# A change to a kernel

A Trainium2 kernel in raw Bass. Each change is traced through the code before it is run; then its result is given, and at the end why.

## The inputs

From the reference program:

~~~python
D_MODEL = 1024
BATCH = 1
SEQ = 256
DEPTH = 1
N_MIXERS = 2
EPS = 1e-5
CONV_WIDTH = 31
CONF_INNER = D_MODEL
SSM_EXPAND = 2
D_INNER = SSM_EXPAND * D_MODEL
SSM_HEAD_DIM = 64
SSM_HEADS = D_INNER // SSM_HEAD_DIM
SSM_GROUPS = 8
SSM_STATE = 128
SSM_CONV = 4
SSD_CHUNK = 128
SSM_CONV_DIM = D_INNER + 2 * SSM_GROUPS * SSM_STATE
SSM_IN_WIDTH = 2 * D_INNER + 2 * SSM_GROUPS * SSM_STATE + SSM_HEADS
N_EXPERTS = 32
TOP_K = 4
D_FF = D_MODEL
SWIGLU_LIMIT = 7.0
SWIGLU_ALPHA = 1.702
MOE_BLOCK = 256
kernel_name = 'hybrid_conformer_mamba2_moe_adaln'
~~~

The reference program's inputs, by name, type and shape:

~~~text
x: float32 [1, 256, 1024]
c: float32 [1, 1024]
ada_w: float32 [1, 1024, 6144]
ada_b: float32 [1, 6144]
mix_norm_g: float32 [1, 1024]
ffn_norm_g: float32 [1, 1024]
conf_pw1_w: float32 [1, 1024, 2048]
conf_pw1_b: float32 [1, 2048]
conf_dw_w: float32 [1, 31, 1024]
conf_dw_b: float32 [1, 1024]
conf_ln_g: float32 [1, 1024]
conf_ln_b: float32 [1, 1024]
conf_pw2_w: float32 [1, 1024, 1024]
conf_pw2_b: float32 [1, 1024]
ssm_in_w: float32 [0, 1024, 6176]
ssm_conv_w: float32 [0, 4, 4096]
ssm_conv_b: float32 [0, 4096]
ssm_dt_bias: float32 [0, 32]
ssm_a_log: float32 [0, 32]
ssm_d: float32 [0, 32]
ssm_norm_g: float32 [0, 2048]
ssm_out_w: float32 [0, 2048, 1024]
router_w: float32 [1, 1024, 32]
router_b: float32 [1, 32]
exp_w1: float32 [1, 32, 1024, 2048]
exp_b1: float32 [1, 32, 2048]
exp_w2: float32 [1, 32, 1024, 1024]
exp_b2: float32 [1, 32, 1024]
final_norm_g: float32 [1024]
~~~

## The kernel

This version passes the check below. Parts that the changes do not touch are left out, as marked.

~~~python
from contextlib import ExitStack
import concourse.bass as bass
from concourse import mybir
F32 = mybir.dt.float32
BF16 = mybir.dt.bfloat16
I32 = mybir.dt.int32
U32 = mybir.dt.uint32
ALU = mybir.AluOpType
ACT = mybir.ActivationFunctionType
AX = mybir.AxisListType
P = 128
EPS = 1e-5
LIMIT = 7.0
ALPHA = 1.702
TOP_K = 4
SMALL = 32
MIDDLE = 64
WIDE = 128
RING = 12
UNROLL = 2
SHIFTS = 4
PE_STEPS = 6
BLK = 32
def build_trunk(nc, x, c, ada_w, ada_b, mix_g, ffn_g, pw1_w, pw1_b, dw_w, dw_b, ln_g, ln_b,
                pw2_w, pw2_b, router_w, router_b, exp_w1, exp_b1, exp_w2, exp_b2, final_g, out):
    T, D = x.shape[1], x.shape[2]
    E = router_w.shape[2]
    F = exp_w2.shape[2]
    TAPS = dw_w.shape[1]
    PAD = TAPS - 1
    KT = D // P
    TT = T // P
# ... lines 33 to 40 stand in the diff
    number = {what: n for n, what in enumerate(stream)}
# ... lines 42 to 44 left out
    with ctx:
        def sb(name, shape, dt=F32):
            return ctx.enter_context(nc.sbuf_tensor(name, shape, dt))
        def sem(name):
            return ctx.enter_context(nc.semaphore(name))
# ... lines 50 to 52 left out
        hT = sb("hT", [P, KT, T])
        h2 = hT[:, :, :].rearrange("p k s -> p (k s)").rearrange("p (t d) -> p t d", t=TT)
        acc = sb("acc", [P, TT, D])
        STEPS = (TAPS + SHIFTS - 1) // SHIFTS
        NB = P // BLK
# ... lines 58 to 60 left out
        UB = 8
# ... lines 62 to 64 left out
        hsplit = arena[:, 0:3 * TT * D // 2].bitcast(BF16).rearrange("p (t a d) -> p a t d", a=3, t=TT)
        scratch = sb("scratch", [P, KT, T])
# ... lines 67 to 73 stand in the diff
        onehotT = sb("onehotT", [P, 2, TT, P])
# ... lines 75 to 83 stand in the diff
        xg = sb("xg", [P, 2, KT, WIDE])
        xgflat = xg[:, :, :, :].rearrange("p a k s -> p (a k s)")
        dwrow = xgflat[:, 0:2 * P].rearrange("p (h j c) -> p h j c", h=2, j=SHIFTS)
# ... lines 87 to 93 stand in the diff
        dwcol = sb("dwcol", [P, KT, LATE])
# ... lines 95 to 97 left out
        modrow = [actT[:, 4 * n:4 * n + 4, :].rearrange("p q c -> p (q c)") for n in range(2)]
        ysb = sb("ysb", [P, 2, H])
# ... lines 100 to 110 stand in the diff
        rstd2 = sb("rstd2", [P, TT])
# ... lines 112 to 114 left out
        b2f = sb("b2f", [P, H])
        g2half = sb("g2half", [P, H])
        pw2b_row = g2half[0:64, :]
# ... lines 118 to 126 stand in the diff
        before = sb("before", [P, P], BF16)
# ... lines 128 to 132 left out
        logit = sb("logit", [P, TT, E])
# ... lines 134 to 161 left out
        onehot_bf = sb("onehot_bf", [P, 2, TT, WIDE], BF16)
# ... lines 163 to 172 left out
        bank = [ctx.enter_context(nc.psum_tensor(f"bank{n}", [P, 512], F32)) for n in range(8)]
        S_PS = [bank[6:8], bank[4:6]]
        s_x, s_c, s_vec, s_dw, s_b1 = sem("x_in"), sem("c_in"), sem("vec_in"), sem("dw_in"), sem("b1_in")
        s_rw, s_ab, s_b2, s_fng, s_out = sem("rw_in"), sem("ada_rows_in"), sem("b2_in"), sem("fng_in"), sem("out_done")
        s_rows1, s_rows2 = sem("rows_of_g1_spread"), sem("rows_of_g2_spread")
        landed = [sem(f"landed{n}") for n in range(RING)]
        used = sem("chunks_used")
# ... lines 180 to 192 stand in the diff
            ("conv_ready", "conv_squared", "sums_ready", "mean_squared", "variance_ready"))
        s_cent, s_silu, s_eye = sem("centred"), sem("silu_ready"), sem("eye_ready")
# ... lines 195 to 202 stand in the diff
            ("h_lo", "gate_ready", "gate_turned", "gateT_ready", "b2_rows_zeroed"))
        dve = sem("vector_steps")
        pool_s = sem("gpsimd_steps")
        sel_ready, xg_done, xg_ready, oT_done, oT_ready = (sem(n) for n in
            ("select_ready", "gathered", "xg_ready", "onehot_turned", "onehotT_ready"))
        g_clamped, sig_ready, act_ready, aT_done, aT_ready = (sem(n) for n in
            ("g_clamped", "sigmoid_ready", "act_ready", "act_turned", "actT_ready"))
        y_ready, sc_done, acc_done, u_clamped, mid_act = (sem(n) for n in
# ... lines 211 to 215 left out
        C0, MG, PB1, DB, LG, LB, AB, VECS = 0, 8, 16, 32, 40, 48, 56, 72
        def w_slot(n):
            return ring[:, n % RING, :]
        def chunk_in(n):
            return landed[n % RING], 16 * (n // RING + 1)
# ... lines 221 to 223 left out
        SIZES = [(MIDDLE, WIDE), (SMALL, MIDDLE)]
# ... lines 225 to 227 left out
        def either(eng, is_wide, sizes, emit):
            with eng.If(is_wide > 0):
                emit(sizes[1])
            with eng.Else():
                emit(sizes[0])
# ... lines 233 to 239 left out
        def _(sp):
            sp.dma_start(acc[:, :, :], x[0].rearrange("(t p) d -> p t d", p=P)).then_inc(s_x, 16)
            pw1_v = pw1_w[0].rearrange("(k p) (h n) -> p h k n", p=P, h=2)
            for n, (what, k) in enumerate(stream):
# ... lines 244 to 246 left out
                if what == "ada":
                    src = ada_w[0, (k % KT) * P:(k % KT + 1) * P, k // KT * 2048:(k // KT + 1) * 2048]
                elif what == "pw1":
                    dst = dst.rearrange("p (h k n) -> p h k n", h=2, k=KT)
                    src = pw1_v[:, :, :, k * P:(k + 1) * P]
# ... lines 252 to 260 stand in the diff
                    sp.dma_start(rb_row[:, :], router_b[0].partition_broadcast(P)).then_inc(s_rw, 16)
                    sp.dma_start(b1f, exp_b1[0]).then_inc(s_b1, 16)
                    for g in range(2):
                        for j in range(4):
                            at = (g + 1) * 2 * D + j * H
# ... lines 266 to 302 left out
        def _(pool):
            n = [0]
            def step(ins):
                n[0] += 1
                ins.then_inc(pool_s, 1)
# ... lines 308 to 314 left out
            pool.affine_select(out=before[:, :], in_=before[:, :], compare_op=ALU.is_gt, fill=0.0,
                               base=0, pattern=[[1, P]], channel_multiplier=-1).then_inc(s_const, 1)
# ... lines 317 to 325 left out
            pool.memset(ushift, 0.0).then_inc(s_pad, 1)
# ... lines 327 to 338 stand in the diff
        def _(a):
            n = [0]
            def step(ins):
                n[0] += 1
                ins.then_inc(act_s, 1)
                return n[0]
# ... lines 345 to 356 left out
            for t in range(TT):
                a.activation(flat[:, t * D:(t + 1) * D], acc[:, t, :], ACT.Square,
                             accum_out=ssq[:, t:t + 1]).then_inc(s_sq, 1)
            a.wait_ge(s_const_v, 1)
            a.wait_ge(s_sq, TT)
# ... lines 362 to 369 stand in the diff
                    a.dma_start(dwrow[16 * q:16 * q + 16, h, :, :],
# ... lines 371 to 380 stand in the diff
                    a.wait_ge(p_taps, t - 1)
# ... lines 382 to 389 left out
                a.activation(csq[:, t % 2, :], conv[:, t, :], ACT.Square).then_inc(s_csq, 1)
# ... lines 391 to 398 stand in the diff
                             bias=vcol[:, PB1 + 8 + t:PB1 + 9 + t]).then_inc(s_glu, 1)
# ... lines 400 to 418 left out
            def squared(t, r):
                a.wait_ge(s_x2, 2 * t + r + 1)
                a.activation(stat if r else glu[:, :, :].rearrange("p b s -> p (b s)"), acc[:, t, r * H:(r + 1) * H], ACT.Square,
                             accum_out=ssq2[:, t, r:r + 1]).then_inc(s_sq2, 1)
            def rooted(t):
                a.wait_ge(s_base, t + 1)
# ... lines 425 to 437 stand in the diff
                a.activation(hsplit[:, 0, t, r * H:(r + 1) * H], h2[:, t, r * H:(r + 1) * H], ACT.Copy).then_inc(s_hi, 1)
            def mid(t, r):
                a.wait_ge(s_rest, 2 * t + r + 1)
                a.activation(hsplit[:, 1, t, r * H:(r + 1) * H], h2[:, t, r * H:(r + 1) * H], ACT.Copy).then_inc(s_mid, 1)
# ... lines 442 to 463 stand in the diff
                             accum_out=psum4[:, t:t + 1]).then_inc(s_prob, 1)
            def xg_out(cnt, b, m):
                a.wait_ge(xg_done, cnt)
                if m == WIDE:
                    a.activation(xg[:, b, 0:4, :], bank[4][:, :].rearrange("p (k s) -> p k s", k=4), ACT.Copy)
                    a.activation(xg[:, b, 4:8, :], bank[5][:, :].rearrange("p (k s) -> p k s", k=4),
                                 ACT.Copy).then_inc(xg_ready, 1)
                else:
                    a.activation(xg[:, b, :, 0:m], bank[4][:, 0:KT * m].rearrange("p (k s) -> p k s", k=KT),
                                 ACT.Copy).then_inc(xg_ready, 1)
# ... lines 474 to 483 left out
            def actT_out(i2, m):
                q = KT * m // WIDE // 2
                for h in range(2):
                    a.wait_ge(aT_done, i2 + (h + 1))
                    a.activation(actT[:, q * h:q * h + q, :],
                                 bank[5 - h][:, 0:q * P].rearrange("p (q s) -> p q s", q=q),
                                 ACT.Copy).then_inc(aT_ready, 1)
            def item(it, j, ws):
# ... lines 492 to 494 left out
                oT_out(i + (j + 2), 1 - j)
# ... lines 496 to 503 stand in the diff
                for j in range(UNROLL):
# ... lines 505 to 525 left out
        def _(v):
            n = [0]
            def step(ins):
                n[0] += 1
                ins.then_inc(dve, 1)
                return n[0]
            def link(ins):
                v.wait_ge(dve, step(ins))
# ... lines 534 to 550 left out
            v.wait_ge(dve, n[0])
# ... lines 552 to 559 stand in the diff
            link(v.reciprocal(frstd[:, :], fin[:, :]))
            for t in range(TT):
                v.tensor_scalar(diag[:, t, :], ident[:, :], frstd[:, t:t + 1], None, ALU.mult).then_inc(s_diag, 1)
            def rstd_out(k):
                v.wait_ge(s_root, k)
                v.reciprocal(rstd, root).then_inc(s_rstd, 1)
                v.wait_ge(s_rstd, k)
            def over_tiles(ap, k):
# ... lines 568 to 599 stand in the diff
                if t >= 2:
                    v.wait_ge(p_taps, t - 1)
                at = NB * (t % 4)
# ... lines 603 to 641 left out
            def sums(t):
                v.wait_ge(s_conv, t + 1)
                v.wait_ge(s_csq, t + 1)
                if t == 0:
                    v.tensor_copy(stat[:, 0:T], conv[:, 0, :])
                    v.tensor_copy(stat[:, T:2 * T], csq[:, 0, :]).then_inc(s_stat, 1)
                else:
                    v.wait_ge(s_stat, t)
                    v.tensor_tensor(stat[:, 0:T], stat[:, 0:T], conv[:, t, :], ALU.add)
# ... lines 651 to 660 stand in the diff
                if t + 1 < KT:
# ... lines 662 to 681 left out
            v.wait_ge(used, number["ada", 2 * KT - 1] + 1)
            v.tensor_tensor(modrow[0], bank[6][:, :], ada_rows[0], ALU.add).then_inc(s_row, 1)
            v.wait_ge(s_cent, 4)
# ... lines 685 to 691 stand in the diff
            link(v.tensor_tensor(modrow[1], bank[7][:, :], ada_rows[1], ALU.add))
            v.scalar_tensor_tensor(out=modrow[1][0:64, :], in0=modrow[1][0:64, :], scalar=1.0, in1=ffng_row[:, :],
# ... lines 694 to 716 stand in the diff
                return step(v.tensor_tensor(h2[:, t, half(r)], bank[1 + 2 * t + r][:, :], g1_row[:, half(r)], ALU.mult))
            def residual(t, r, done):
                v.wait_ge(dve, done)
                v.tensor_tensor(acc[:, t, half(r)], acc[:, t, half(r)], h2[:, t, half(r)], ALU.add).then_inc(s_x2, 1)
            def scaled(t, r):
                v.wait_ge(s_x2, 2 * t + r + 1)
                step(v.tensor_tensor(h2[:, t, half(r)], acc[:, t, half(r)], a2_row[:, half(r)], ALU.mult))
            def base(t):
                v.wait_ge(s_sq2, 2 * t + 1)
                v.tensor_scalar(base2[:, t:t + 1], ssq2[:, t, 0:1], 1.0 / D, EPS, ALU.mult, ALU.add).then_inc(s_base, 1)
# ... lines 727 to 729 left out
            def modulated(t, r):
                v.scalar_tensor_tensor(out=h2[:, t, half(r)], in0=h2[:, t, half(r)], scalar=rstd2[:, t:t + 1],
# ... lines 732 to 737 stand in the diff
                v.wait_ge(s_mid, 2 * t + r + 1)
                v.tensor_tensor(hsplit[:, 2, t, half(r)], h2[:, t, half(r)], hsplit[:, 1, t, half(r)],
# ... lines 740 to 748 stand in the diff
                v.tensor_scalar(negm[:, t:t + 1], top[:, t, 0:1], -1.0, None, ALU.mult).then_inc(s_negm, 1)
# ... lines 750 to 756 left out
# ... lines 757 to 781 stand in the diff
# ... lines 782 to 784 left out
# ... lines 785 to 798 stand in the diff
# ... lines 799 to 804 left out
                v.tensor_copy(bias_of[:, b, 0:m], bsel[:, bass.ds(e, 1)].to_broadcast([3 * E, m])
# ... lines 806 to 820 stand in the diff
                step(v.tensor_scalar(gatek[:, t, :], prob[:, t, :], rp4[:, t:t + 1], None, ALU.mult))
# ... lines 822 to 826 left out
            link(v.tensor_reduce(gate[:, :, 1:E + 1], gates4[:, :, :, :].rearrange("p t k e -> p t e k"), AX.X,
                                 ALU.add))
# ... lines 829 to 836 stand in the diff
                    ins = v.scalar_tensor_tensor(out=acc[:, t, r * H:(r + 1) * H], in0=S_PS[t][r][:, :],
# ... lines 838 to 885 left out
            for where, ranks, most_rows in ((slice(3, E + 1, 6), slice(THIRD, 2 * THIRD), MIDDLE),
# ... lines 887 to 891 left out
                step(v.tensor_copy(nexte[0:1, slice(where.start - 1, E, where.step)], ranked_e[0:1, ranks]))
# ... lines 893 to 898 stand in the diff
                                        op0=ALU.mult, op1=ALU.add))
# ... lines 900 to 903 left out
# ... lines 904 to 909 stand in the diff
                v.tensor_copy(bsel[:, E + 1:E + 2], bsel[:, bass.ds(e + 1, 1)]).then_inc(s_xcol, 1)
# ... lines 911 to 954 left out
            v.scalar_tensor_tensor(out=acc[:, 1, :], in0=acc[:, 1, :], scalar=frstd[:, 1:2], in1=fng,
                                   op0=ALU.mult, op1=ALU.mult).then_inc(s_fin2, 1)
        @block.tensor
        def _(pe):
            mm, tr = pe.matmul, pe.transpose
# ... lines 960 to 983 stand in the diff
                    ins = mm(bank[3 + k // 2][:, (k % 2) * T + t * P:(k % 2) * T + (t + 1) * P],
                             acc[:, t, k * P:(k + 1) * P], diag[:, t, :], start=True, stop=True)
# ... lines 986 to 1018 stand in the diff
            for k in range(KT):
# ... lines 1020 to 1034 stand in the diff
                pe.wait_ge(s_sa, t + 1)
                if t >= 2:
                    pe.wait_ge(s_conv, t - 1)
                for q in range(PE_STEPS):
                    for g in range(NB):
                        ins = mm(bank[3 + t % 2][BLK * g:BLK * g + BLK, 0:T], taps_w[:, t % 2, q, g, :],
# ... lines 1041 to 1060 stand in the diff
            ada(KT + 2)
            ada(KT + 3)
            pe.wait_ge(s_stat, KT)
            mm(bank[5][:, :], mean_of[:, :], stat, start=True, stop=True).then_inc(p_st, 1)
# ... lines 1065 to 1068 left out
            def pw2(t, r, k):
# ... lines 1070 to 1122 stand in the diff
            pos = bank[0]
# ... lines 1124 to 1127 left out
            mm(pos[:, 2 * E:3 * E], ones_bf[:, :], mask_bf[:, 1, :], start=False, stop=True).then_inc(p_pos, 1)
# ... lines 1129 to 1132 left out
            def gather(b, m):
                per = 512 // m
                for k in range(KT):
                    for part in range(3):
                        for t in range(TT):
# ... lines 1138 to 1143 stand in the diff
                    for r in range(2):
# ... lines 1145 to 1167 left out
            def down(i, i2, m):
# ... lines 1169 to 1176 left out
                for f in range(KT):
# ... lines 1178 to 1187 left out
                    if f % 2:
                        ins.then_inc(used, 1)
            def class_at(at):
                return pe.value_load(wide[0:1, bass.ds(at, 1)], min_val=0, max_val=1)
# ... lines 1192 to 1207 stand in the diff
                either(pe, prev, SIZES[1 - j], lambda m: scatter(1 - b, m))
# ... lines 1209 to 1214 stand in the diff
                either(pe, cur, SIZES[j], lambda m: down(i, i2, m))
                return after
# ... lines 1217 to 1225 stand in the diff
            ins.then_inc(p_gT, 1)
# ... lines 1227 to 1272 left out
~~~

## The check

Each version is built for the chip and then run in the instruction-level simulator with its race detector on. The run must end, and the outputs must be finite and agree with the reference within bounds. A version can fail by a data race, a semaphore race, a deadlock, NaN or inf, wrong values, a read of memory that it has not written, or a refusal by the build. The simulator fills memory that was never written with NaN and refuses most reads of bytes that still belong to an earlier tile.

## Change 1, to the kernel above

~~~diff
--- before.py
+++ after.py
@@ -33,8 +33,8 @@
     H = F // 2
     EXTRA = 8
     NCH = 12
-    stream = [("scale", q) for q in range(4)] + [("pw1", 0)] + [("shift", q) for q in range(4)]
-    for t in range(1, KT):
+    stream = [("ada", k) for k in range(KT)]
+    for t in range(KT):
         stream += [("pw1", t)]
     stream += [("ada", KT + k) for k in range(2 * KT)]
     stream += [("pw2", q) for q in range(4)]
@@ -67,7 +67,7 @@
         flat = scratch[:, :, :].rearrange("p k s -> p (k s)")
         taps_w = flat.rearrange("p (b q g c) -> p b q g c", b=2, q=STEPS, g=NB)
         g_lim, u_lim = ([flat[:, (2 * n + h) * H:(2 * n + h + 1) * H] for h in range(2)] for n in range(2))
-        x2T = flat[:, 0:D].rearrange("p (k s) -> p k s", k=KT)
+        h2T = flat[:, 0:D].rearrange("p (k s) -> p k s", k=KT)
         glu = sb("glu", [P, 2, T])
         gate4 = glu[:, 0, :].rearrange("p (t r e) -> p t r e", t=TT, r=4)
         onehot = sb("onehot", [P, 2, TT, P])
@@ -75,9 +75,7 @@
         vrow = onehot[:, 0, 0, :]
         root, rstd = (onehotT[:, n, :, :].rearrange("p t c -> p (t c)") for n in range(2))
         diag = onehot[:, 1, :, :]
-        sh1wide = root.rearrange("p (k n) -> p k n", k=KT)
         gbias_row = onehotT[0:64, :, :, :].rearrange("p b t c -> p (b t c)")
-        crow = glu[:, 1, :]
         vcol = sb("vcol", [P, 72])
         wcol = sb("wcol", [P, 2, STEPS, 16])
         eye = sb("eye", [P, BLK])
@@ -87,7 +85,6 @@
         act = sb("act", [P, F])
         actT = sb("actT", [P, 8, P])
         g1_row, xb_row = xgflat[:, 0:D], xgflat[:, D:2 * D]
-        sh2wide = act[:, :].rearrange("p (k n) -> p k n", k=KT)
         dwlate = xgflat[0:LATE, 2 * P:2 * P + D]
         ubuf = xgflat[:, 2 * P + D:2 * P + D + 2 * (UB + T)].rearrange("p (b s) -> p b s", b=2)
         late = act[:, 0:2 * T].rearrange("p (b s) -> p b s", b=2)
@@ -100,11 +97,8 @@
         cact = sb("cact", [P, KT])
         cwide = sb("cwide", [P, KT, 32])
         ada_rows = [ysb[:, n, :] for n in range(2)]
-        sc1, sh1, sh2 = sb("sc1", [P, KT]), sb("sh1", [P, KT]), sb("sh2", [P, KT])
+        modcol = sb("modcol", [P, 2 * KT])
         a1 = sb("a1", [P, KT])
-        a2 = sb("a2", [P, KT])
-        sel2 = sb("sel2", [P, 2])
-        sel1 = sb("sel1", [P, 1])
         ssq2 = sb("ssq2", [P, TT, 2])
         base2 = sb("base2", [P, TT])
         root2 = sb("root2", [P, TT])
@@ -118,9 +112,7 @@
         ffng_row = sb("ffng_row", [64, H])
         g2full = sb("g2full", [P, D])
         rw = sb("rw", [P, KT, E])
-        arw = sb("arw", [P, KT, E])
         rb_row = sb("rb_row", [P, E])
-        log_row = sb("log_row", [P, E])
         ident = sb("ident", [P, P])
         mean_of = sb("mean_of", [P, P])
         ones_bf = sb("ones_bf", [P, P], BF16)
@@ -180,13 +172,11 @@
         s_const, s_const_v = sem("const_ready"), sem("const_v_ready")
         p_c, p_vec, p_dw, p_x, v_vec, v_dw = (sem(n) for n in
             ("c_turned", "vec_turned", "dw_turned", "xn_turned", "vcol_ready", "dwcol_ready"))
-        s_sq, s_fr0, s_diag, s_sel = sem("x_squared"), sem("x_root"), sem("diagonals_ready"), sem("selectors_ready")
+        s_sq, s_fr0, s_diag = sem("x_squared"), sem("x_root"), sem("diagonals_ready")
         p_st, s_root, s_rstd = sem("stat_ready"), sem("root_ready"), sem("rstd_ready")
         s_cact, s_cwide = sem("cact_ready"), sem("cwide_ready")
         s_bhi, s_brest, s_bmid, s_b1s = sem("b1_high"), sem("b1_rest"), sem("b1_middle"), sem("b1_split")
         s_row, p_row, s_mod, s_h = sem("modrow_ready"), sem("modrow_turned"), sem("mod_ready"), sem("h_ready")
-        p_sh, p_t0, s_sw, s_crow, p_corr, s_fix = (sem(n) for n in
-            ("shift_row_done", "first_tile_done", "shift_spread", "first_bias_row", "first_bias_turned", "first_bias_ready"))
         s_glu, s_u, s_sv, s_sa, s_tapw, p_taps, s_pad = (sem(n) for n in
             ("glu_ready", "u_ready", "u_shifted_by_dve", "u_shifted_by_act", "tap_weights_ready", "pe_taps_done", "pads_zeroed"))
         s_conv, s_csq, s_stat, s_m2, s_var = (sem(n) for n in
@@ -195,8 +185,7 @@
         s_nrm = sem("ln_normed")
         p_y, s_x2, s_sq2, s_root2, s_h2 = sem("pw2_done"), sem("x2_ready"), sem("x2_squared"), sem("x2_root"), sem("h2_ready")
         s_base = sem("mean_square_of_half")
-        s_gbias, p_xt, s_xt, s_arw, s_sh2w, p_lrow = (sem(n) for n in
-            ("gated_bias_row", "x2_turned", "x2T_ready", "router_scaled", "shift2_spread", "logit_row_done"))
+        s_gbias, p_xt, s_xt = sem("gated_bias_row"), sem("h2_turned"), sem("h2T_ready")
         p_log, s_logit, s_hi, s_rest, s_mid = sem("logits_done"), sem("logit_ready"), sem("h_hi"), sem("h_rest"), sem("h_mid")
         s_negm, s_prob, s_mask, p_pos, s_tab = sem("negmax_ready"), sem("prob_ready"), sem("mask_ready"), sem("pos_done"), sem("tables_ready")
         s_lov, s_gate, p_gT, s_gT, s_b2z = (sem(n) for n in
@@ -252,9 +241,7 @@
                 else:
                     dst = dst.rearrange("p (a n) -> p a n", a=2)
                     two = slice(2 * k * P, (2 * k + 2) * P)
-                    src = (pw2_w[0, two, :] if what == "pw2" else
-                           ada_w[0, two, D:2 * D] if what == "scale" else ada_w[0, two, 0:D]
-                           ).rearrange("(a p) n -> p a n", p=P)
+                    src = pw2_w[0, two, :].rearrange("(a p) n -> p a n", p=P)
                 sp.dma_start(dst, src).then_inc(landed[n % RING], 16)
                 if n == RING - 1:
                     sp.dma_start(rw[:, :, :], router_w[0].rearrange("(k p) e -> p k e", p=P)).then_inc(s_rw, 16)
@@ -327,12 +314,12 @@
             def spread(to, row, landing):
                 for j in range(2):
                     pool.partition_broadcast(to[:, j * H:(j + 1) * H], row[32 * j:32 * j + 1, :]).then_inc(landing, 1)
-            pool.wait_ge(s_row, 3)
+            pool.wait_ge(s_row, 2)
             spread(g1_row, modrow[0][0:64, :], s_rows1)
             pool.wait_ge(s_gbias, 1)
             spread(xb_row, gbias_row, s_rows1)
             spread(sh2_row, modrow[0][64:128, :], s_rows1)
-            pool.wait_ge(s_row, 4)
+            pool.wait_ge(s_row, 3)
             spread(a2_row, modrow[1][0:64, :], s_rows2)
             spread(g2full[:, :], modrow[1][64:128, :], s_rows2)
         @block.scalar
@@ -362,8 +349,6 @@
             a.activation(fin[:, :], ssq[:, :], ACT.Sqrt, scale=1.0 / D, bias=eps[:, 0:1]).then_inc(s_fr0, 1)
             a.wait_ge(p_vec, 1)
             a.activation(vcol[:, :], bank[0][:, 0:VECS], ACT.Copy).then_inc(v_vec, 1)
-            a.wait_ge(used, number["scale", 3] + 1)
-            a.activation(modrow[0], bank[7][:, :], ACT.Copy).then_inc(s_row, 1)
             a.wait_ge(s_pad, 1)
             for q in range(PE_STEPS):
                 for h in range(2):
@@ -371,10 +356,8 @@
                                 dw_w[0, SHIFTS * q:SHIFTS * q + SHIFTS, h * 512:(h + 1) * 512].rearrange(
                                     "j (g c) -> g j c", c=BLK)).then_inc(s_dw, 16)
             a.dma_start(dwlate, dw_w[0, PE_STEPS * SHIFTS:TAPS, :]).then_inc(s_dw, 16)
-            a.wait_ge(p_sh, 1)
-            a.activation(modrow[1], bank[7][:, :], ACT.Copy).then_inc(s_row, 1)
-            a.wait_ge(used, number["shift", 3] + 1)
-            a.activation(crow, bank[0][:, T:2 * T], ACT.Copy).then_inc(s_crow, 1)
+            a.wait_ge(used, number["ada", KT - 1] + 1)
+            a.activation(modrow[0], bank[7][:, :], ACT.Copy).then_inc(s_row, 1)
             def shifts_act(t):
                 a.wait_ge(s_u, t + 1)
                 if t >= 2:
@@ -391,8 +374,6 @@
             a.wait_ge(s_pad, 3)
             for t in range(KT):
                 a.wait_ge(used, number["pw1", t] + 1)
-                if t == 0:
-                    a.wait_ge(s_fix, 1)
                 if t >= 2:
                     a.wait_ge(s_u, t - 1)
                 a.activation(glu[:, t % 2, :], bank[1 + t % 2][:, T:2 * T], ACT.Sigmoid,
@@ -425,13 +406,13 @@
                 a.wait_ge(s_sq2, 2 * t + 2)
                 a.activation(root2[:, t:t + 1], ssq2[:, t, 1:2], ACT.Sqrt, scale=1.0 / D,
                              bias=base2[:, t:t + 1]).then_inc(s_root2, 1)
-            def x2T_out(t, r, b):
+            def h2T_out(t, r, b):
                 a.wait_ge(p_xt, 2 * t + r + 1)
                 if t == 0:
                     a.wait_ge(s_b1s, 1)
                 else:
                     a.wait_ge(p_log, 1)
-                a.activation(x2T[:, 4 * r:4 * r + 4, :], bank[b][:, :].rearrange("p (k s) -> p k s", k=4),
+                a.activation(h2T[:, 4 * r:4 * r + 4, :], bank[b][:, :].rearrange("p (k s) -> p k s", k=4),
                              ACT.Copy).then_inc(s_xt, 1)
             def high(t, r):
                 a.wait_ge(s_h2, 2 * t + r + 1)
@@ -442,22 +423,20 @@
             squared(0, 0)
             squared(0, 1)
             rooted(0)
-            x2T_out(0, 0, 5)
-            x2T_out(0, 1, 6)
+            h2T_out(0, 0, 5)
+            h2T_out(0, 1, 6)
             high(0, 0)
             high(0, 1)
             mid(0, 0)
             mid(0, 1)
             squared(1, 0)
-            x2T_out(1, 0, 1)
             squared(1, 1)
             rooted(1)
-            x2T_out(1, 1, 2)
+            h2T_out(1, 0, 1)
+            h2T_out(1, 1, 2)
             high(1, 0)
             high(1, 1)
             a.dma_start(fng, final_g.partition_broadcast(P)).then_inc(s_fng, 16)
-            mid(1, 0)
-            mid(1, 1)
             a.wait_ge(s_negm, TT)
             for t in range(TT):
                 a.activation(prob[:, t, :], top[:, t, 0:TOP_K], ACT.Exp, bias=negm[:, t:t + 1],
@@ -496,8 +475,10 @@
                 either(a, ws[j + 1], SIZES[j], lambda m: actT_out(i2, m))
             a.wait_ge(s_tab, 1)
             w0 = a.value_load(wide[0:1, 1:2], min_val=0, max_val=1)
+            either(a, w0, SIZES[0], lambda m: xg_out(1, 0, m))
             oT_out(1, 0)
-            either(a, w0, SIZES[0], lambda m: xg_out(1, 0, m))
+            mid(1, 0)
+            mid(1, 1)
             a.wait_ge(s_seq, 4)
             with a.Fori(0, E // UNROLL) as it:
                 ws = widths(a, it)
@@ -552,8 +533,6 @@
             step(v.memset(tie[:, 0:1], -float(E * E * E)))
             v.tensor_reduce(eye[:, :], ident[:, :].rearrange("p (j c) -> p c j", j=SHIFTS), AX.X, ALU.add
                             ).then_inc(s_eye, 1)
-            link(v.tensor_tensor(sel2[:, :], ident[:, bass.ds(0, 2, 32)], ident[:, bass.ds(64, 2, 32)], ALU.add))
-            v.tensor_reduce(sel1[:, :], sel2[:, :], AX.X, ALU.add).then_inc(s_sel, 1)
             v.wait_ge(s_cact, 1)
             v.tensor_copy(cwide[:, :, :], cact[:, :].unsqueeze(2).to_broadcast([P, KT, 32])).then_inc(s_cwide, 1)
             v.wait_ge(s_fr0, 1)
@@ -568,32 +547,23 @@
                 return ap.unsqueeze(1).to_broadcast([P, k, T])
             def normed(k):
                 return bank[3 + k // 2][:, (k % 2) * T:(k % 2 + 1) * T]
-            def column(to, at, bias):
-                v.tensor_tensor(to[:, :].rearrange("p (r q) -> p r q", r=2),
-                                bank[0][:, at:at + KT].rearrange("p (q r) -> p r q", r=2),
-                                vcol[:, bias:bias + KT].rearrange("p (r q) -> p r q", r=2), ALU.add).then_inc(s_mod, 1)
             v.wait_ge(v_vec, 1)
             v.wait_ge(p_row, 1)
-            column(sc1, P, AB + KT)
+            v.tensor_tensor(modcol[:, :].rearrange("p (j q) -> p j q", j=4),
+                            bank[0][:, P:P + 16].rearrange("p (q j) -> p j q", j=4),
+                            vcol[:, AB:AB + 16].rearrange("p (j q) -> p j q", j=4), ALU.add).then_inc(s_mod, 1)
             v.wait_ge(s_mod, 1)
-            link(v.scalar_tensor_tensor(out=a1[:, :], in0=sc1[:, :], scalar=1.0, in1=vcol[:, MG:MG + KT],
+            link(v.scalar_tensor_tensor(out=a1[:, :], in0=modcol[:, KT:2 * KT], scalar=1.0, in1=vcol[:, MG:MG + KT],
                                         op0=ALU.add, op1=ALU.mult))
             v.wait_ge(p_x, 1)
             for k in range(KT):
-                v.tensor_scalar(hT[:, k, :], normed(k), a1[:, k:k + 1], None, ALU.mult).then_inc(s_h, 1)
+                v.tensor_scalar(hT[:, k, :], normed(k), a1[:, k:k + 1], modcol[:, k:k + 1],
+                                ALU.mult, ALU.add).then_inc(s_h, 1)
             v.wait_ge(p_dw, 1)
             v.tensor_copy(wcol[:, :, :, :], bank[2][:, 0:2 * P].rearrange("p (h q g) -> p h q g", h=2, q=STEPS)
                           ).then_inc(v_dw, 1)
             v.tensor_copy(dwcol[:, :, :], bank[2][:, 2 * P:2 * P + KT * LATE].rearrange("p (k m) -> p k m", k=KT)
                           ).then_inc(v_dw, 1)
-            v.wait_ge(p_row, 2)
-            column(sh1, P + KT, AB)
-            v.wait_ge(s_mod, 2)
-            v.tensor_copy(sh1wide, sh1[:, :].unsqueeze(2).to_broadcast([P, KT, 32])).then_inc(s_sw, 1)
-            v.wait_ge(p_t0, 1)
-            for k in range(KT):
-                v.tensor_scalar(hT[:, k, :], normed(k), a1[:, k:k + 1], sh1[:, k:k + 1],
-                                ALU.mult, ALU.add).then_inc(s_h, 1)
             v.wait_ge(v_dw, 2)
             v.wait_ge(s_eye, 1)
             def tap_weights(t):
@@ -651,10 +621,6 @@
                     v.tensor_tensor(stat[:, T:2 * T], stat[:, T:2 * T], csq[:, t % 2, :], ALU.add).then_inc(s_stat, 1)
             v.wait_ge(s_pad, 3)
             tap_weights(0)
-            v.wait_ge(p_corr, 1)
-            v.tensor_tensor(vcol[:, bass.ds(PB1, 2, 8)], bank[0][:, P + 16:P + 18], vcol[:, bass.ds(PB1, 2, 8)],
-                            ALU.add).then_inc(s_fix, 1)
-            v.wait_ge(s_fix, 1)
             for t in range(KT):
                 gated(t)
                 shifts_dve(t)
@@ -685,7 +651,7 @@
             for q in range(4):
                 v.tensor_tensor(conv[:, 2 * q:2 * q + 2, :], conv[:, 2 * q:2 * q + 2, :],
                                 over_tiles(rstd, 2), ALU.mult).then_inc(s_nrm, 1)
-            v.wait_ge(s_row, 3)
+            v.wait_ge(s_row, 2)
             v.wait_ge(s_nrm, 4)
             v.tensor_tensor(gbias_row, modrow[0][0:64, :], pw2b_row, ALU.mult).then_inc(s_gbias, 1)
             v.wait_ge(used, number["ada", 3 * KT - 1] + 1)
@@ -694,23 +660,18 @@
                                    op0=ALU.add, op1=ALU.mult).then_inc(s_row, 1)
             v.wait_ge(s_bhi, 1)
             v.tensor_tensor(b1r, b1f, b1s[0:E, :], ALU.subtract).then_inc(s_brest, 1)
-            v.wait_ge(p_row, 3)
-            turned = [bank[0][:, T + 16 * g:T + 16 * g + 16].rearrange("p (q j) -> p j q", j=4) for g in range(2)]
-            v.tensor_copy(sh2[:, :].rearrange("p (j q) -> p j q", j=2), turned[0][:, 2:4, :]).then_inc(s_mod, 1)
-            v.tensor_copy(a2[:, :].rearrange("p (j q) -> p j q", j=2), turned[1][:, 0:2, :]).then_inc(s_mod, 1)
-            v.wait_ge(s_mod, 4)
-            v.tensor_copy(sh2wide, sh2[:, :].unsqueeze(2).to_broadcast([P, KT, P])).then_inc(s_sh2w, 1)
-            v.wait_ge(s_rw, 32)
-            v.tensor_tensor(arw[:, :, :], rw[:, :, :], a2[:, :].unsqueeze(2).to_broadcast([P, KT, E]), ALU.mult
-                            ).then_inc(s_arw, 1)
             v.wait_ge(s_rows1, 6)
             for t in range(TT):
                 step(v.tensor_tensor(acc[:, t, :], acc[:, t, :], xb_row, ALU.add))
             v.wait_ge(s_brest, 1)
             v.wait_ge(s_bmid, 2)
             v.tensor_tensor(b1s[2 * E:3 * E, :], b1r, b1m, ALU.subtract).then_inc(s_b1s, 1)
-            v.wait_ge(p_lrow, 1)
-            link(v.tensor_tensor(log_row[:, :], bank[0][:, 3 * P:3 * P + E], rb_row[:, :], ALU.add))
+            v.wait_ge(s_rows2, 4)
+            for r in range(2):
+                step(v.tensor_copy(g2half[64 * r:64 * r + 64, :], g2full[64 * r:64 * r + 64, r * H:(r + 1) * H]))
+            v.wait_ge(s_b2, 32)
+            v.wait_ge(dve, n[0])
+            v.tensor_tensor(ysb[:, 0, :], b2f[:, :], g2half[:, :], ALU.mult).then_inc(y_ready, 1)
             def half(r):
                 return slice(r * H, (r + 1) * H)
             def gated_y(t, r):
@@ -732,6 +693,7 @@
                                        in1=sh2_row[:, half(r)], op0=ALU.mult, op1=ALU.add).then_inc(s_h2, 1)
             def rest_of(t, r):
                 v.wait_ge(s_hi, 2 * t + r + 1)
+                v.wait_ge(p_xt, 2 * t + r + 1)
                 v.tensor_tensor(h2[:, t, half(r)], h2[:, t, half(r)], hsplit[:, 0, t, half(r)], ALU.subtract
                                 ).then_inc(s_rest, 1)
             def low(t, r):
@@ -740,9 +702,7 @@
                                 ALU.subtract).then_inc(s_lov, 1)
             def logits(t):
                 v.wait_ge(p_log, t + 1)
-                v.scalar_tensor_tensor(out=logit[:, t, :], in0=bank[7][:, t * E:(t + 1) * E],
-                                       scalar=rstd2[:, t:t + 1], in1=log_row[:, :],
-                                       op0=ALU.mult, op1=ALU.add).then_inc(s_logit, 1)
+                v.tensor_tensor(logit[:, t, :], bank[7][:, t * E:(t + 1) * E], rb_row[:, :], ALU.add).then_inc(s_logit, 1)
                 v.wait_ge(s_logit, t + 1)
             def choose(t):
                 link(v.max(top[:, t, :], logit[:, t, :]))
@@ -757,25 +717,24 @@
             done = [gated_y(0, r) for r in range(2)]
             for r in range(2):
                 residual(0, r, done[r])
-            v.wait_ge(s_rows2, 4)
             for r in range(2):
                 scaled(0, r)
             base(0)
             normed2(0)
             for r in range(2):
                 modulated(0, r)
-            for r in range(2):
-                rest_of(0, r)
+            v.wait_ge(s_rw, 32)
             v.wait_ge(p_y, 2)
             residual(1, 0, gated_y(1, 0))
             scaled(1, 0)
+            for r in range(2):
+                rest_of(0, r)
+            base(1)
             logits(0)
             choose(0)
             for r in range(2):
                 low(0, r)
-            for r in range(2):
-                step(v.tensor_copy(g2half[64 * r:64 * r + 64, :], g2full[64 * r:64 * r + 64, r * H:(r + 1) * H]))
-            base(1)
+            step(v.memset(gate4, 0.0))
             v.wait_ge(used, CH_EXP)
             residual(1, 1, gated_y(1, 1))
             scaled(1, 1)
@@ -785,14 +744,12 @@
             modulated(1, 1)
             logits(1)
             choose(1)
-            rest_of(1, 0)
             v.wait_ge(p_pos, 1)
             link(v.scalar_tensor_tensor(out=slot[:, :, 1:E + 1], in0=bank[0][:, 0:TT * E].rearrange("p (t e) -> p t e", t=TT),
                                         scalar=1.0, in1=mask[:, :, :], op0=ALU.add, op1=ALU.mult))
             link(v.tensor_scalar(slot[:, :, 1:E + 1], slot[:, :, 1:E + 1], -1.0, None, ALU.add))
             counts = bank[0][:, TT * E:TT * E + E]
             v.tensor_scalar(wide[:, 1:2], counts[:, 0:1], float(MIDDLE), None, ALU.is_gt).then_inc(s_tab, 1)
-            rest_of(1, 1)
             v.wait_ge(s_tab, 1)
             def select(e, b, m):
                 iota = {SMALL: iota_s[:, :, :].rearrange("p a s -> p (a s)"), WIDE: iota_w[:, :],
@@ -806,15 +763,10 @@
                               ).then_inc(sel_ready, 1)
             w0 = v.value_load(wide[0:1, 1:2], min_val=0, max_val=1)
             either(v, w0, SIZES[0], lambda m: select(1, 0, m))
-            low(1, 0)
-            low(1, 1)
             step(v.scalar_tensor_tensor(out=key[:, :], in0=counts, scalar=float(E), in1=tie[:, :],
                                         op0=ALU.mult, op1=ALU.add))
             step(v.tensor_scalar(over[:, :], counts, float(WIDE), None, ALU.is_gt))
             step(v.tensor_scalar(over2[:, :], counts, float(WIDE + SMALL), None, ALU.is_gt))
-            v.wait_ge(s_b2, 32)
-            v.tensor_tensor(ysb[:, 0, :], b2f[:, :], g2half[:, :], ALU.mult).then_inc(y_ready, 1)
-            step(v.memset(gate4, 0.0))
             v.wait_ge(s_prob, TT)
             link(v.reciprocal(rp4[:, :], psum4[:, :]))
             for t in range(TT):
@@ -829,8 +781,6 @@
             for t in range(TT):
                 v.tensor_copy(gate4[:, t, bass.ds(0, 2, 2), :], gate[:, t, 1:E + 1].unsqueeze(1).to_broadcast([P, 2, E])
                               ).then_inc(s_gate, 1)
-            v.wait_ge(p_gT, 1)
-            v.tensor_copy(onehotT[:, 1, :, :], bank[7][:, 0:T].rearrange("p (t c) -> p t c", t=TT)).then_inc(s_gT, 1)
             def accumulate(i2, at, t):
                 v.wait_ge(sc_done, i2 + t + 1)
                 for r in range(2):
@@ -893,6 +843,8 @@
             v.tensor_copy(most[:, :], eps[:, :]).then_inc(s_seq, 1)
             link(v.tensor_reduce(extra_n[:, :], over[:, :], AX.X, ALU.add))
             v.tensor_copy(extras[:, :], extra_n[:, :]).then_inc(s_seq, 1)
+            v.wait_ge(p_gT, 1)
+            v.tensor_copy(onehotT[:, 1, :, :], bank[7][:, 0:T].rearrange("p (t c) -> p t c", t=TT)).then_inc(s_gT, 1)
             v.tensor_copy(negm[:, 0:1], eps[:, :]).then_inc(acc_done, 1)
             link(v.tensor_scalar(first[:, :], iota_e[:, :], -1.0, float(E), ALU.mult, ALU.add))
             link(v.scalar_tensor_tensor(out=first[:, :], in0=over2[:, :], scalar=2.0 * E, in1=first[:, :],
@@ -904,6 +856,11 @@
             link(v.scalar_tensor_tensor(out=order[:, :], in0=orderw[:, :], scalar=-2.0 * E, in1=order[:, :],
                                         op0=ALU.mult, op1=ALU.add))
             v.tensor_scalar(eidx[:, :], order[0:1, :], -1.0, float(E), ALU.mult, ALU.add).then_inc(s_seq, 1)
+            v.wait_ge(xg_done, 1)
+            for r in range(2):
+                rest_of(1, r)
+            for r in range(2):
+                low(1, r)
             v.wait_ge(s_seq, 4)
             def prepare_extra(e):
                 step(v.tensor_scalar(slot[:, :, E + 1:E + 2], slot[:, :, bass.ds(e + 1, 1)], float(-WIDE), None, ALU.add))
@@ -960,24 +917,16 @@
             pe.wait_ge(s_const, 6)
             pe.wait_ge(s_c, 16)
             tr(bank[1][:, 0:KT], vrow[0:KT, :], ident[0:KT, 0:KT]).then_inc(p_c, 1)
-            def half_row(what, q):
-                n = number[what, q]
+            def ada(kk):
+                g, k = kk // KT, kk % KT
+                n = number["ada", kk]
                 pe.wait_ge(*chunk_in(n))
-                w = w_slot(n).rearrange("p (a n) -> p a n", a=2)
-                for at in range(2):
-                    for r in range(2):
-                        j = 2 * at + r
-                        ins = mm(bank[7][32 * j:32 * j + 32, :], cwide[:, 2 * q + at, :], w[:, at, r * H:(r + 1) * H],
-                                 start=(q == 0), stop=(q == 3))
-                return ins
-            def half_column(n, at):
-                pe.wait_ge(s_row, n + 1)
-                for q in range(4):
-                    ins = mm(bank[0][:, at + 2 * q:at + 2 * q + 2], modrow[n][:, q * P:(q + 1) * P], sel2[:, :],
-                             start=True, stop=True)
-                ins.then_inc(p_row, 1)
+                for j in range(4):
+                    ins = mm(bank[7 - g % 2][32 * j:32 * j + 32, :], cwide[:, k, :], w_slot(n)[:, 512 * j:512 * j + 512],
+                             start=(k == 0), stop=(k == KT - 1))
+                ins.then_inc(used, 1)
             pe.wait_ge(s_cwide, 1)
-            half_row("scale", 0).then_inc(used, 1)
+            ada(0)
             pe.wait_ge(s_diag, TT)
             for k in range(KT):
                 for t in range(TT):
@@ -986,33 +935,8 @@
             ins.then_inc(p_x, 1)
             pe.wait_ge(s_vec, 16 * 6)
             tr(bank[0][:, 0:VECS], vrow[0:VECS, :], ident[0:VECS, 0:VECS]).then_inc(p_vec, 1)
-            for q in range(1, 4):
-                half_row("scale", q).then_inc(used, 1)
-            pe.wait_ge(v_vec, 1)
-            pe.wait_ge(s_sel, 1)
-            half_column(0, P)
-            def ada(kk):
-                g, k = kk // KT, kk % KT
-                n = number["ada", kk]
-                pe.wait_ge(*chunk_in(n))
-                for j in range(4):
-                    ins = mm(bank[7 - g % 2][32 * j:32 * j + 32, :], cwide[:, k, :], w_slot(n)[:, 512 * j:512 * j + 512],
-                             start=(k == 0), stop=(k == KT - 1))
-                ins.then_inc(used, 1)
-            def pw1_half(t, h):
-                w = w_slot(number["pw1", t]).rearrange("p (h k n) -> p h k n", h=2, k=KT)
-                for k in range(KT):
-                    if t < 2 and h == 0:
-                        pe.wait_ge(s_h, t * KT + k + 1)
-                    ins = mm(bank[1 + t % 2][:, h * T:(h + 1) * T], w[:, h, k, :], hT[:, k, :],
-                             start=(k == 0), stop=(k == KT - 1))
-                return ins
-            pe.wait_ge(*chunk_in(number["pw1", 0]))
-            pw1_half(0, 0)
-            pw1_half(0, 1).then_inc(p_t0, 1)
-            for q in range(4):
-                ins = half_row("shift", q)
-            ins.then_inc(p_sh, 1)
+            for k in range(1, KT - 1):
+                ada(k)
             pe.wait_ge(s_dw, 16 * (2 * PE_STEPS + 1))
             for h in range(2):
                 tr(bank[2][:, h * P:(h + 1) * P], dwrow[:, h, :, :].rearrange("p j c -> p (j c)"), ident[:, :])
@@ -1020,15 +944,13 @@
                 ins = tr(bank[2][:, 2 * P + k * LATE:2 * P + (k + 1) * LATE], dwlate[:, k * P:(k + 1) * P],
                          ident[0:LATE, 0:LATE])
             ins.then_inc(p_dw, 1)
-            pe.wait_ge(s_mod, 1)
-            half_column(1, P + KT)
-            pe.wait_ge(s_sw, 1)
-            w = w_slot(number["pw1", 0]).rearrange("p (h k n) -> p h k n", h=2, k=KT)
-            for k in range(KT):
-                j = k % 4
-                ins = mm(bank[0][32 * j:32 * j + 32, T:2 * T].rearrange("p (h n) -> p h n", h=2), sh1wide[:, k, :],
-                         w[:, :, k, :], start=(k < 4), stop=(k >= 4))
-            ins.then_inc(used, 5)
+            ada(KT - 1)
+            pe.wait_ge(s_row, 1)
+            pe.wait_ge(v_vec, 1)
+            for q in range(4):
+                ins = mm(bank[0][:, P + 4 * q:P + 4 * q + 4], modrow[0][:, q * P:(q + 1) * P], ident[:, bass.ds(0, 4, 32)],
+                         start=True, stop=True)
+            ins.then_inc(p_row, 1)
             def taps(t):
                 pe.wait_ge(s_tapw, t + 1)
                 pe.wait_ge(s_sv, t + 1)
@@ -1041,20 +963,23 @@
                                  ushift[:, t % 2, g, SHIFTS * q:SHIFTS * q + T],
                                  start=(q == 0), stop=(q == PE_STEPS - 1))
                 ins.then_inc(p_taps, 1)
-            pe.wait_ge(v_dw, 2)
-            for t in range(1, KT):
-                pe.wait_ge(*chunk_in(number["pw1", t]))
+            for t in range(KT):
+                n = number["pw1", t]
+                pe.wait_ge(*chunk_in(n))
+                w = w_slot(n).rearrange("p (h k n) -> p h k n", h=2, k=KT)
+                if t == 1:
+                    pe.wait_ge(v_dw, 2)
                 if t >= 2:
                     pe.wait_ge(s_u, t - 1)
-                pw1_half(t, 0)
-                if t == 1:
-                    pe.wait_ge(s_crow, 1)
-                    for h in range(2):
-                        ins = mm(bank[0][:, P + 16 + h:P + 17 + h], crow[:, h * P:(h + 1) * P], sel1[:, :],
-                                 start=True, stop=True)
-                    ins.then_inc(p_corr, 1)
-                pw1_half(t, 1).then_inc(used, 1)
-                taps(t - 1)
+                for h in range(2):
+                    for k in range(KT):
+                        if t == 0 and h == 0:
+                            pe.wait_ge(s_h, k + 1)
+                        ins = mm(bank[1 + t % 2][:, h * T:(h + 1) * T], w[:, h, k, :], hT[:, k, :],
+                                 start=(k == 0), stop=(k == KT - 1))
+                ins.then_inc(used, 1)
+                if t:
+                    taps(t - 1)
             ada(KT)
             ada(KT + 1)
             taps(KT - 1)
@@ -1070,53 +995,39 @@
                 w = w_slot(number["pw2", k // 2]).rearrange("p (a n) -> p a n", a=2)
                 return mm(bank[1 + 2 * t + r][:, :], conv[:, k, t * P:(t + 1) * P], w[:, k % 2, r * H:(r + 1) * H],
                           start=(k == 0), stop=(k == KT - 1))
-            def turn_x2(t, r, b):
-                pe.wait_ge(s_x2, 2 * t + r + 1)
+            def turn_h2(t, r, b):
+                pe.wait_ge(s_h2, 2 * t + r + 1)
                 for k in range(4):
-                    ins = tr(bank[b][:, k * P:(k + 1) * P], acc[:, t, (4 * r + k) * P:(4 * r + k + 1) * P], ident[:, :])
+                    ins = tr(bank[b][:, k * P:(k + 1) * P], h2[:, t, (4 * r + k) * P:(4 * r + k + 1) * P], ident[:, :])
                 ins.then_inc(p_xt, 1)
             def route(t):
                 for k in range(KT):
                     if k % 4 == 0:
                         pe.wait_ge(s_xt, 2 * t + k // 4 + 1)
-                    ins = mm(bank[7][:, t * E:(t + 1) * E], x2T[:, k, :], arw[:, k, :], start=(k == 0), stop=(k == KT - 1))
+                    ins = mm(bank[7][:, t * E:(t + 1) * E], h2T[:, k, :], rw[:, k, :], start=(k == 0), stop=(k == KT - 1))
                 ins.then_inc(p_log, 1)
             for k in range(KT):
                 if k % 2 == 0:
                     pe.wait_ge(*chunk_in(number["pw2", k // 2]))
                 pe.wait_ge(s_silu, k + 1)
-                if k == 4:
-                    pe.wait_ge(s_row, 4)
-                    for g in range(2):
-                        for q in range(4):
-                            at = T + 16 * g + 4 * q
-                            ins = mm(bank[0][:, at:at + 4], modrow[g][:, q * P:(q + 1) * P], ident[:, bass.ds(0, 4, 32)],
-                                     start=True, stop=True)
-                    ins.then_inc(p_row, 1)
                 for r in range(2):
                     ins = pw2(0, r, k)
             ins.then_inc(p_y, 1)
             for k in range(KT):
                 ins = pw2(1, 0, k)
             ins.then_inc(p_y, 1)
-            pe.wait_ge(s_sh2w, 1)
+            pe.wait_ge(s_rw, 32)
+            turn_h2(0, 0, 5)
+            turn_h2(0, 1, 6)
             for k in range(KT):
-                ins = mm(bank[0][:, 3 * P:3 * P + E], sh2wide[:, k, :], rw[:, k, :], start=(k == 0), stop=(k == KT - 1))
-            ins.then_inc(p_lrow, 1)
-            turn_x2(0, 0, 5)
-            turn_x2(0, 1, 6)
-            for k in range(4):
+                if k == 4:
+                    pe.wait_ge(s_row, 3)
+                    route(0)
                 ins = pw2(1, 1, k)
                 if k % 2:
                     ins.then_inc(used, 1)
-            pe.wait_ge(s_arw, 1)
-            route(0)
-            turn_x2(1, 0, 1)
-            for k in range(4, KT):
-                ins = pw2(1, 1, k)
-                if k % 2:
-                    ins.then_inc(used, 1)
-            turn_x2(1, 1, 2)
+            turn_h2(1, 0, 1)
+            turn_h2(1, 1, 2)
             pe.wait_ge(s_logit, 1)
             route(1)
             pe.wait_ge(s_mask, TT)
@@ -1138,6 +1049,14 @@
                             ins = mm(bank[4 + k // per][:, k % per * m:(k % per + 1) * m],
                                      hsplit[:, part, t, k * P:(k + 1) * P], onehot_bf[:, b, t, 0:m],
                                      start=(part == 0 and t == 0), stop=(part == 2 and t == TT - 1))
+                ins.then_inc(xg_done, 1)
+            def first_gather(m):
+                per = 512 // m
+                for k in range(KT):
+                    to = bank[4 + k // per][:, k % per * m:(k % per + 1) * m]
+                    for part in range(3):
+                        mm(to, hsplit[:, part, 0, k * P:(k + 1) * P], onehot_bf[:, 0, 0, 0:m], start=(part == 0), stop=False)
+                    ins = mm(to, h2[:, 1, k * P:(k + 1) * P], onehot[:, 0, 1, 0:m], start=False, stop=True)
                 ins.then_inc(xg_done, 1)
             def scatter(b, m):
                 for t in range(TT):
@@ -1192,16 +1111,16 @@
             def item(it, j, prev, cur):
                 i, i2, b = it * UNROLL, it * (2 * UNROLL) + 2 * j, j
                 i = i + j
-                pe.wait_ge(xg_ready, i + 1)
-                pe.wait_ge(oT_ready, i + 1)
                 def first(m):
                     if m == WIDE:
                         pe.wait_ge(y_ready, i + 1)
                     up_bias(b, m)
+                    pe.wait_ge(xg_ready, i + 1)
                     up(i, b, m, range(2))
                 either(pe, cur, SIZES[j], first)
                 pe.wait_ge(s_seq, 1)
                 after = class_at(it * UNROLL + (j + 2))
+                pe.wait_ge(oT_ready, i + 1)
                 pe.wait_ge(y_ready, i + 1)
                 pe.wait_ge(s_gT, 1)
                 pe.wait_ge(acc_done, i2 + 1)
@@ -1209,6 +1128,7 @@
                 either(pe, cur, SIZES[j], lambda m: up(i, b, m, range(2, KT)))
                 pe.wait_ge(sel_ready, i * 5 + 10)
                 pe.wait_ge(acc_done, i2 + 3)
+                pe.wait_ge(s_lov, 2 * TT)
                 either(pe, after, SIZES[1 - j], lambda m: gather(1 - b, m))
                 turn_onehot(1 - b)
                 pe.wait_ge(xg_ready, i + 2)
@@ -1217,9 +1137,9 @@
             pe.wait_ge(s_tab, 1)
             w0 = pe.value_load(wide[0:1, 1:2], min_val=0, max_val=1)
             pe.wait_ge(sel_ready, 5)
+            pe.wait_ge(s_lov, TT)
+            either(pe, w0, SIZES[0], first_gather)
             turn_onehot(0)
-            pe.wait_ge(s_lov, 2 * TT)
-            either(pe, w0, SIZES[0], lambda m: gather(0, m))
             pe.wait_ge(s_gate, TT)
             for t in range(TT):
                 ins = tr(bank[7][:, t * P:(t + 1) * P], gate4[:, t, :, :].rearrange("p r e -> p (r e)"), ident[:, :])
~~~

### Trace

Step 1. Hunks in order.
- `stream`: 8 "ada", 8 "pw1", 16 "ada", 4 "pw2".
- Renames and removals: `x2T` becomes `h2T`; `sh1wide`, `crow`, `sh2wide`, `sc1/sh1/sh2`, `a2`, `sel1/2`, `arw`, `log_row` and their semaphores go; `modcol` [P,16] arrives.
- SP: one "pw2" source.
- Pool: `s_row` thresholds 3,4 become 2,3.
- ACT: one modrow copy, no `s_fix`; order of `h2T_out`, `squared`, `rooted`; `mid(1,*)` moves behind `xg_out(1,0)` and `oT_out(1,0)`.
- DVE: `modcol`; one hT pass; early `g2half` and bias product; `rest_of`, `base(1)`, `memset(gate4)` and the gateT copy move; `rest_of/low(1,*)` follow `xg_done`.
- PE: `ada` for group 0, plain pw1 loop, `turn_h2`, `route` with `rw`, `first_gather`, moved waits in `item`.

Step 2. Stream numbers. ada 0..7 are 0..7, pw1 t is 8+t, ada 8..23 are 16..31, pw2 is 32..35: 36 chunks. The old list had 4+1+4+7+16+4 = 36, so totals agree. PE consumes ada 0, ada 1..6, ada 7, pw1 0..7, ada 8 on, and each does `then_inc(used, 1)`. Thus `used` equals chunk number plus one at every wait: 8 for ada 7, 9 for pw1 0, 24 for ada 15, 32 for ada 23. pw2(1,1) adds 4 at odd k, giving 36. The counts hold.

Step 3. Group 0 layout. `bank[7 - g % 2]` is bank 7 for g=0. Row block j holds columns 512j to 512j+511 of shift then scale. The four `ident[:, bass.ds(0, 4, 32)]` products put block j at column P+4q+j, and "p (q j) -> p j q" gives index 4j+q. So `modcol[0:8]` is shift and `modcol[8:16]` is scale, matching `vcol[:, AB:AB+16]`. `a1` takes the scale and hT adds `modcol[:, k:k+1]`, after `v.wait_ge(s_mod, 1)`.

Step 4. Does the early phase cycle? ACT issues its 13 dw DMAs before `a.wait_ge(used, ...)` for ada 7. PE waits for `s_dw` at 16*13 = 208, then runs ada(7). ACT copies bank 7, raising `s_row` to 1; PE then produces `p_row`. DVE makes modcol and hT; pw1 0 waits `s_h, k+1`. No back edge appears. Bank 0 is read by ACT for vcol, and `pe.wait_ge(v_vec, 1)` precedes the new writes. Bank 2 holds tap transposes; the t=1 write waits `v_dw, 2`.

Step 5. Without `s_fix`, may ACT read `vcol` stale as the sigmoid bias? ACT wrote it with `v_vec`; PE waited on that before pw1, and ACT waits for `used` 9. The path is a completed write, then PE, then ACT.

Step 6. `s_row`: ACT 1, DVE modrow[0] 2, DVE modrow[1] 3. The waits at 1 (PE), 2 (DVE, Pool) and 3 (Pool, PE at k=4) match. modrow[0] is rewritten only after DVE passed `p_row`, so PE's read is over. Ada group 2 enters bank 7 after PE saw `s_row` 1.

Step 7. Early bias product. `pw2b_row` aliases `g2half`; its reader posts `s_gbias`, Pool consumes that, and DVE waits `s_rows1, 6` before overwriting. `g2half` copies follow `s_rows2, 4`, and `v.wait_ge(dve, n[0])` precedes the product. `ysb[:, 0]` was `ada_rows[0]`, read before `s_row` 2. The `s_b2` DMA issue lies in left-out lines; if it waited for `used` above 32 this earlier wait could stall. No printed line shows that.

Step 8. Tile 0. DVE reaches `modulated(0, r)` using only ACT's squared and rooted. PE `turn_h2(0,0,5)` waits `s_h2, 1`; ACT copies after `p_xt`, then high. DVE posts residual(1,0), then `rest_of(0,r)` waits `s_hi` and `p_xt`, so PE's transpose has read h2 before the subtraction. ACT mid(0,*) follows `s_rest`, then squared(1,0) on `s_x2` 3. `base(1)` waits `s_sq2` 3, available because `rest_of(0)` precedes it. `route(0)` needs `s_xt` 2, and low(0) needs `s_mid` 1,2. All resolve.

Step 9. `gate4` is `glu[:, 0, :]`, and `squared(t, 0)` dumps squares over all of glu. Could squared(1,0) land after the moved memset? `base(1)` waits `s_sq2, 3`, squared(1,0)'s increment, and stands before the memset. squared(1,1) writes `stat`. The zeroes survive.

Step 10. Tile 1. PE finishes pw2(1,1), raising `used` to 36. DVE does residual(1,1), ACT squared(1,1) and rooted(1) without needing h2T first; lines 782 to 784 are left out, and modulated(1,1) posts the last `s_h2`. `turn_h2(1,*)` uses banks 1 and 2, whose old results gated_y(0,*) has read. `h2T_out(1,*)` waits `p_log, 1`, so route(0) has finished with h2T. route(1) waits `s_logit, 1` before touching bank 7 again. Logits are h2T times rw plus `rb_row`, algebraically the old result; PE and DVE each wait `s_rw, 32`.

Step 11. `first_gather` operands. Tile 0 parts are complete at `s_lov` 2: each low waited `s_mid`, each rest waited `s_hi`. Tile 1 uses `h2[:, 1, ...]` and `onehot[:, 0, 1, 0:m]`, both F32, in SBUF, starting at partition 0. h2's writers posted `s_h2` 3 and 4, which turn_h2(1,*) awaited. The onehot writers sit in left-out select lines; `sel_ready, 5` is awaited, and that select precedes the gate calculation. Is accumulation sound? For each k, part 0 has start=True, two adds follow, then the F32 product with start=False. The Trainium skill's PSUM page says `first_mm` clears bits over the whole bank, not data; the k groups run one after another, so no open sum is lost. With m=64 there are 8 groups in bank 4; with m=128, four each in banks 4 and 5.

Step 12. When is h2 tile 1 split? `v.wait_ge(xg_done, 1)` precedes `rest_of(1, r)`, so the subtraction cannot reach h2 while PE reads it. The increment is on the last matmul, and the skill's TensorE page states matmuls complete in program order. ACT runs xg_out(1), oT_out(1), then mid(1,*), matching PE's gather then turn. DVE low(1) waits `s_mid` 3,4 before its loop. PE requires `s_lov` 4 only before the second gather, whose `sel_ready` 10 needs DVE's later work too. `s_gate`, `p_gT` and `s_gT` are produced before DVE needs mid(1), so there is no cycle.

Step 13. Moved waits in `item`. `up` still waits `xg_ready, i + 1` before reading xg; `up_bias` runs ahead of it. xg_out reads banks 4 and 5. The bank of `up_bias` and of `turn_onehot` is in left-out lines, so disjointness cannot be shown here. The scatter, which needs onehotT and uses banks 4 to 7, still stands after `oT_ready, i + 1`. `b1s` is ordered through `s_b1s` to `h2T_out` to `s_xt`. xg overlays `g1_row` and `xb_row`, whose last readers precede `s_h2` 4.

Step 14. Weighing. No printed line yields a fault. The riskiest new access is PE's F32 read of `h2[:, 1]` against the later split, closed by `v.wait_ge(xg_done, 1)`. What remains open is the `s_b2` issue point and the unseen bank choices. The forecast is that the version passes.

Verdict before the run: it passes the check (chance of passing: 82 in 100).

### Result

The version passed the check. It also gave the right result on a Trainium2 chip.

## Why change 1 passed

A near version deadlocked:

~~~text
DeadlockException: Deadlock detected!
simulate(): machine quiescent with 22 timeline(s) still parked — deadlock:
  Core 0: DVE waits for ACT, ACT waits for PE, PE waits for DVE.
  The program has branches, so an instruction said to be still to come may never run.
  Core 0: DVE is stuck at I-1433 (Reciprocal, kernel.py:690): x2_root (Sem168) is 1 and must be >= 2. ACT I-641 (Activation, kernel.py:407)
~~~

From that version to this one:

~~~diff
--- before.py
+++ after.py
@@ -431,7 +431,7 @@
             mid(0, 1)
             squared(1, 0)
-            h2T_out(1, 0, 1)
             squared(1, 1)
             rooted(1)
+            h2T_out(1, 0, 1)
             h2T_out(1, 1, 2)
             high(1, 0)
~~~

The place most easily broken is the scalar engine's order for tile 1. `turn_h2` now waits `s_h2`, where the old `turn_x2` waited only `s_x2`. So the transposed data must already be normalised, and `modulated(1, r)` uses `rstd2[:, t:t + 1]`, which depends on the root from `rooted(1)`. This version issues `squared(1, 0)`, `squared(1, 1)`, `rooted(1)` and only then `h2T_out(1, 0, 1)`.

The near version keeps `h2T_out(1, 0, 1)` between the two squarings. That call waits `p_xt` at 3, which `turn_h2(1, 0, 1)` raises after `s_h2` reaches 3, which `modulated(1, 0)` raises. The vector engine cannot get there without the second root, which stands behind `h2T_out` on the scalar engine.

The message shows this cycle: DVE is stuck at a Reciprocal because x2_root is 1 and must be >= 2, ACT waits for PE, and PE waits for DVE. The awaited I-641 is likely the Sqrt in `rooted(1)`, and the Reciprocal is likely in the left-out `normed2`. The deciding rule comes from code and message: each engine meets its own waits in program order, so a producer queued behind a wait on its own result never runs.

The trace in hindsight. Step 10 decided it, with "ACT squared(1,1) and rooted(1) without needing h2T first", though it neither quoted the new order nor followed the cycle that the old position of `h2T_out(1, 0, 1)` would close. Step 10 rested partly on the left-out `normed2`.

Step 7 left the `s_b2` issue point open, step 11 the onehot writers inside `select`, and step 13 the banks of `up_bias` and `turn_onehot`. The simulator pass settles these for the simulated run: no stall and no race was reported. The separate chip run gave the right result.

To carry over. When a consumer moves from raw data to normalised data, follow its new wait back through the statistics and check that no engine queues the consumer's read-out ahead of the statistic it has to produce.
